# A change to a kernel

A Trainium2 kernel in raw Bass for eight cores. Each change is traced through the code before it is run; then its result is given, and at the end why.

## The inputs

From the reference program:

~~~python
D_MODEL = 2048
BATCH = 8
SEQ = 2048
DEPTH = 1
CHUNK = 128
A_WIDTH = D_MODEL
A_GROUPS = 8
A_GROUP_DIM = A_WIDTH // A_GROUPS
B_HEADS = 8
B_HEAD_DIM = D_MODEL // B_HEADS // 2
B_QK = B_HEADS * 2 * B_HEAD_DIM
B_V = B_HEADS * 2 * B_HEAD_DIM
Q_BLOCK = 128
EPS = 1e-6
SUBLN_EPS = 1e-5
SPLIT_SIZES = (A_WIDTH, A_WIDTH, A_WIDTH, B_QK, B_QK, B_V, B_V, D_MODEL, D_MODEL)
IN_COLS = sum(SPLIT_SIZES)
SPLIT_POINTS = tuple(int(v) for v in np.cumsum(SPLIT_SIZES)[:-1])
def setup_inputs(seed: int = 0) -> dict:
    key = jax.random.key(seed)
    ks = jax.random.split(key, 20)
    f32 = jnp.float32
    L = DEPTH
    nrm = lambda k, shape, s: jax.random.normal(k, shape, f32) * s
    return {
        "x": jax.random.normal(ks[0], (BATCH, SEQ, D_MODEL), f32),
        "c": jax.random.normal(ks[1], (BATCH, D_MODEL), f32),
        "w_ada": nrm(ks[2], (L, D_MODEL, 3 * D_MODEL), 0.5 * D_MODEL ** -0.5),
        "b_ada": nrm(ks[3], (L, 3 * D_MODEL), 0.01),
        "norm_gain": 1.0 + nrm(ks[4], (L, D_MODEL), 0.02),
        "w_in": nrm(ks[5], (L, D_MODEL, IN_COLS), D_MODEL ** -0.5),
        "ln_v_gain": 1.0 + nrm(ks[6], (L, A_WIDTH), 0.02),
        "ln_v_bias": nrm(ks[7], (L, A_WIDTH), 0.01),
        "w_spatial": nrm(ks[8], (L, A_GROUPS, CHUNK, CHUNK), CHUNK ** -0.5),
        "b_spatial": 1.0 + nrm(ks[9], (L, A_GROUPS, CHUNK), 0.02),
        "lambda_q1": nrm(ks[10], (L, B_HEAD_DIM), 0.1),
        "lambda_k1": nrm(ks[11], (L, B_HEAD_DIM), 0.1),
        "lambda_q2": nrm(ks[12], (L, B_HEAD_DIM), 0.1),
        "lambda_k2": nrm(ks[13], (L, B_HEAD_DIM), 0.1),
        "subln_gain": 1.0 + nrm(ks[14], (L, 2 * B_HEAD_DIM), 0.02),
        "w_branch_a": nrm(ks[15], (L, A_WIDTH, D_MODEL), A_WIDTH ** -0.5),
        "w_branch_b": nrm(ks[16], (L, B_V, D_MODEL), B_V ** -0.5),
        "w_out": nrm(ks[17], (L, D_MODEL, D_MODEL), D_MODEL ** -0.5),
        "final_norm_gain": 1.0 + nrm(ks[18], (D_MODEL,), 0.02),
    }
~~~

## The kernel

This version passes the check below. Parts that the changes do not touch are left out, as marked.

~~~python
import math
from contextlib import ExitStack
import numpy as np
import concourse.bass as bass
import concourse.mybir as mybir
from concourse.bass_utils import run_bass_kernel_spmd
F32 = mybir.dt.float32
BF16 = mybir.dt.bfloat16
AF = mybir.ActivationFunctionType
ALU = mybir.AluOpType
AX = mybir.AxisListType
LAM_INIT = 0.8 - 0.6 * math.exp(-0.3 * 0)
EPS = 1e-6
SUBLN_EPS = 1e-5
def build_program(S, D):
    NT = S // 128
    NB = S // 512
    DC = D // 128
    ND = D // 512
    H = D // 256
    G = D // 256
    NR = H * NT
    assert S == 2048 and D == 2048
    nc = bass.Bass("TRN2", target_bir_lowering=False)
    def din(name, shape):
        return nc.dram_tensor(name, list(shape), F32, kind="ExternalInput").ap()
# ... lines 27 to 46 left out
    y = nc.dram_tensor("y", [S, D], F32, kind="ExternalOutput").ap()
    yaT = nc.dram_tensor("yaT", [D, S], BF16, kind="Internal").ap()
    ybT = nc.dram_tensor("ybT", [D, S], BF16, kind="Internal").ap()
    sgT = [nc.dram_tensor("sgT%d" % i, [D, S], BF16, kind="Internal").ap() for i in range(2)]
    mT = nc.dram_tensor("mT", [D, S], BF16, kind="Internal").ap()
# ... lines 52 to 54 left out
    BASE = 16512
    RH = BASE
    RG = RH + 65536
    X = RG + 32768
    C = X + 101728
    def at(name, shape, dt, off):
        return nc.alloc_sbuf_tensor_at(name, list(shape), dt, offset=off)
# ... lines 62 to 64 left out
    dist = at("dist", [128, S], F32, C)
    ident_b = at("ident_b", [128, 128], BF16, C + 8192)
# ... lines 67 to 88 left out
    V = [at("V%d" % i, [128, NT, 256], BF16, X + 8192 * i) for i in range(2)]
    gz = at("gz", [128, NT, 256], BF16, X + 16384)
    Sb = [[at("Sb%d%d" % (i, c), [128, S], F32, X + 24576 + 8192 * (2 * i + c)) for c in range(2)] for i in range(2)]
    Eb = [[t[:].bitcast(BF16) for t in p] for p in Sb]
    wT = [at("wT%d" % i, [128, S], BF16, X + 57344 + 4096 * i) for i in range(2)]
    qT = at("qT", [128, 2, S], BF16, X + 65536)
    kT = [at("kT%d" % i, [128, 2, S], BF16, X + 73728 + 8192 * i) for i in range(2)]
    ybst = [at("ybst%d" % i, [128, 2, 512], BF16, X + 90112 + 2048 * i) for i in range(2)]
    tz = [at("tz%d" % i, [128, 256], F32, X + 94208 + 1024 * i) for i in range(2)]
    zt = [at("zt%d" % i, [128, 256], F32, X + 96256 + 1024 * i) for i in range(2)]
    yn = [at("yn%d" % i, [128, 256], BF16, X + 98304 + 512 * i) for i in range(2)]
# ... lines 100 to 109 left out
    gst = [at("gst%d" % i, [128, S], BF16, X + 73728 + 4096 * i) for i in range(2)]
    gstp = [gst[i // 4][:, (i % 4) * 512:(i % 4 + 1) * 512] for i in range(8)]
    XY = at("XY", [128, NT, D], BF16, X)
# ... lines 113 to 149 left out
    NXO = len(xo)
    KQ = [("K", c, tb) for tb in range(NB) for c in range(2)] + [("Q", c, tb) for tb in range(NB) for c in range(2)]
    groups = []
    for tb in range(NB):
        groups += [("K", 0, 0, tb), ("K", 0, 1, tb), ("Q", 0, 0, tb), ("Q", 0, 1, tb)]
    for s in range(NR):
        h, t = divmod(s, NT)
        for q in range(2):
            if t < 8:
                groups.append(("VZ", h, 0, 2 * t + q))
            elif h + 1 < H:
                kind, c, tb = KQ[2 * (t - 8) + q]
                groups.append((kind, h + 1, c, tb))
            else:
                groups.append(("G", 0) + divmod(2 * (t - 8) + q, NB))
    groups += [("G", 1, jj, tb) for jj in range(4) for tb in range(NB)]
    gnum = {gr: n for n, gr in enumerate(groups)}
    nkq, nvz, ngf = [0], [0], [0]
    for gr in groups:
        nkq.append(nkq[-1] + (gr[0] in ("K", "Q")))
        nvz.append(nvz[-1] + (gr[0] == "VZ"))
        ngf.append(ngf[-1] + (gr[0] == "G"))
    def step_groups(s):
        return list(range(16 + 2 * s, 18 + 2 * s)) if s < NR else []
    piece = {}
    for R in range(NR):
        for c in range(2):
            for b in range((R % NT) // 4 + 1):
                piece[(R, c, b)] = len(piece)
    NP_ = len(piece)
    fill = {}
    for s in range(NR + 4):
        if 0 <= s - 3 < NR:
            fill[("y", s - 3)] = len(fill)
        if 0 <= s - 1 < NR:
            for b in range((s - 1) % NT // 8 + 1):
                fill[("w", s - 1, b)] = len(fill)
    def last_fill(R):
        return fill[("w", R, R % NT // 8)]
    jobs = []
    for h in range(H):
        jobs += [("KQ", h), ("VZ", h)]
    jobs += [("G", 0), ("G", 1)]
    jobs += [("V", i) for i in range(ND)]
    jobs += [("A", i) for i in range(D // 256)]
    jobs += [("G", 2), ("ada", 0), ("G", 3), ("ada", 1), ("G", 4), ("ada", 2), ("G", 5), ("ada", 3), ("G", 6), ("G", 7)]
    jobs += [("M", i) for i in range(D // 256)]
    jobs += [("WO", 0), ("WO", 1)]
    jnum = {j: n for n, j in enumerate(jobs)}
    gjobs = jobs[jnum[("G", 2)]:jnum[("M", 0)]]
    landed = []
    total = [0, 0]
    for n, (kind, i) in enumerate(jobs):
        total[n % 2] += 32 if kind in ("KQ", "VZ", "A", "M") else 16
        landed.append(total[n % 2])
    assert jnum[("WO", 0)] % 2 == 0
    with ExitStack() as g:
        def sem(name):
            return g.enter_context(nc.semaphore(name))
        psall = g.enter_context(nc.psum_tensor("psall", [128, 8, 512], F32))
        ps = [psall[:, i, :] for i in range(8)]
        psb = psall[:].bitcast(BF16)
        s_ring = [sem("ring%d_landed" % i) for i in range(2)]
        s_c1 = sem("first_consts_landed")
# ... lines 214 to 233 left out
        s_kq = sem("kq_copied")
        s_vza = sem("v_copied_z_tanh")
        s_zop = sem("z_silu")
        s_gz = sem("z_gain")
        s_gfa = sem("gate_fill_tanh")
        s_gfd = sem("gate_fill_done")
        s_S = sem("score_sums")
        s_ttr = sem("score_biased")
        s_min = sem("score_row_max")
        s_exp = sem("score_exp")
        s_r = sem("map_ratio")
        s_w = sem("maps_combined")
        s_tb = sem("blocks_transposed")
        s_tev = sem("blocks_copied")
        s_pv = sem("pv_sums")
        s_o2 = sem("o_squares")
        s_pl = sem("o_meansq_pool")
        s_rsl = sem("o_rstd")
        s_y = sem("yb_normed")
        s_ybst = [sem("yb%d_stored" % i) for i in range(2)]
        s_wsp = sem("spatial_landed")
        s_wtri = sem("spatial_masked")
        s_wtr = sem("spatial_transposed")
        s_wcp = sem("spatial_f32")
        s_wcb = sem("spatial_bf16")
        s_wsum = sem("spatial_sums")
# ... lines 260 to 271 left out
        s_gev = sem("g_sigmoid")
        s_gst = [sem("sg%d_stored" % i) for i in range(2)]
        s_gsp = [sem("sgp%d_stored" % i) for i in range(8)]
        s_scB = sem("silu_c_wide")
# ... lines 276 to 313 left out
        def wsrc(w, c0, n):
            return w[:, c0:c0 + n].rearrange("(k p) n -> p k n", p=128)
        def load_slab(pool, n):
# ... lines 317 to 328 left out
            else:
# ... lines 330 to 333 left out
                elif kind == "A":
                    lo, hi = wsrc(w_in, i * 256, 256), wsrc(w_in, 2 * D + i * 256, 256)
                else:
                    lo, hi = wsrc(w_a, i * 256, 256), wsrc(w_b, i * 256, 256)
                pool.dma_start(out=slab[s][:, :, 0:256], in_=lo).then_inc(s_ring[s], 16)
                pool.dma_start(out=slab[s][:, :, 256:512], in_=hi).then_inc(s_ring[s], 16)
        def xbuf(tt):
            return tt % 4 if tt < 8 else 4 + tt % 2
        def xuse(tt):
            return tt // 4 + 1 if tt < 8 else (tt - 8) // 2 + 1
        slopes = [2.0 ** (-8.0 * (i + 1) / H) for i in range(H)]
        qscale = 1.0 / math.sqrt(128.0)
        with nc.Block() as block:
            @block.sync
            def _(sp):
# ... lines 349 to 351 left out
                def load_x(tt):
                    sp.dma_start(out=xt[xbuf(tt)][:], in_=x[tt * 128:(tt + 1) * 128, :]).then_inc(s_xt[xbuf(tt)], 16)
                for k in range(DC):
# ... lines 355 to 358 left out
                    if k == 1:
                        sp.dma_start(out=lvec[:], in_=lamv.partition_broadcast(128)).then_inc(s_c2, 16)
                        sp.dma_start(out=G2h[:], in_=sublng.partition_broadcast(128)).then_inc(s_c2, 16)
                        sp.dma_start(out=dist[:], in_=c_dist).then_inc(s_c2, 16)
                        sp.dma_start(out=lng_s[:], in_=lngT).then_inc(s_c2, 16)
                        sp.dma_start(out=lnb_s[:], in_=lnbT).then_inc(s_c2, 16)
                    if k % 2 == 1:
                        tt = k // 2
                        if tt >= 4:
                            sp.wait_ge(s_xs, tt - 3)
                        load_x(tt)
                sp.wait_ge(s_wcd, DC)
                sp.wait_ge(s_wca, DC)
                for tt in range(8, NT):
                    if tt >= 10:
                        sp.wait_ge(s_xs, tt - 1)
                    load_x(tt)
                for gq in range(NB * H):
                    h, tb = divmod(gq, NB)
                    sp.wait_ge(s_tev, fill[("y", 4 * gq + 3)] + 1)
                    sp.dma_start(out=ybT[h * 256:(h + 1) * 256, tb * 512:(tb + 1) * 512].rearrange("(e p) t -> p e t", p=128),
                                 in_=ybst[gq % 2][:]).then_inc(s_ybst[gq % 2], 16)
                    if gq in (NB * H - 3, NB * H - 2):
                        for n_ in (0, 1) if gq == NB * H - 3 else (2, 3):
                            sp.wait_ge(s_gfd, 4 * (n_ + 1))
                            sp.dma_start(out=sgT[0][n_ * 128:(n_ + 1) * 128, :], in_=gst[n_ % 2][:]).then_inc(s_gst[n_ % 2], 16)
                sp.wait_ge(s_S, NP_)
                sp.dma_start(out=wtmp[:], in_=w_sp.rearrange("g t s -> t g s")).then_inc(s_wsp, 16)
                sp.dma_start(out=tril[:], in_=c_tril).then_inc(s_wsp, 16)
                sp.dma_start(out=ident_f[:], in_=c_ident).then_inc(s_wsp, 16)
                sp.dma_start(out=BSt[:], in_=b_sp.partition_broadcast(128)).then_inc(s_wsp, 16)
                for n_ in range(4, 8):
                    sp.wait_ge(s_gfd, 4 * (n_ + 1))
                    sp.dma_start(out=sgT[0][n_ * 128:(n_ + 1) * 128, :], in_=gst[n_ % 2][:]).then_inc(s_gst[n_ % 2], 16)
                for c in range(DC):
                    sp.wait_ge(s_uzd, 12 * (c + 1))
                    sp.dma_start(out=yaT[c * 128:(c + 1) * 128, :], in_=yst[c % 2][:]).then_inc(s_yast[c % 2], 16)
                sp.dma_start(out=gate_bc[:], in_=b_adaG.partition_broadcast(128)).then_inc(s_gb0, 16)
# ... lines 397 to 400 left out
                for n_ in range(8, 28):
                    sp.wait_ge(s_gev, 4 * (n_ - 7))
                    f_, r_ = divmod(n_, DC)
                    sp.dma_start(out=sgT[f_][r_ * 128:(r_ + 1) * 128, :], in_=gst[n_ % 2][:]).then_inc(s_gst[n_ % 2], 16)
                for i in range(2):
                    sp.wait_ge(s_ybst[i], 16 * (NB * H // 2))
                for tb in range(NB):
                    for jj in range(4):
                        q = 4 * tb + jj
                        r_ = 12 + jj
                        sp.wait_ge(s_gev, 80 + q + 1)
                        sp.dma_start(out=sgT[1][r_ * 128:(r_ + 1) * 128, tb * 512:(tb + 1) * 512],
                                     in_=gstp[q % 8]).then_inc(s_gsp[q % 8], 16)
                    sp.dma_start(out=yb_s[tb][:], in_=ybTv[:, :, tb * 512:(tb + 1) * 512]).then_inc(s_yl[tb], 16)
                for i in range(2):
                    sp.wait_ge(s_gst[i], 16 * 14)
                stores = []
                for hh in range(2 * DC):
                    n_, hf = divmod(hh, 2)
                    if hh == 24:
                        for i in range(8):
# ... lines 422 to 424 left out
                    for f2 in range(2):
                        sp.dma_start(out=sg_s[f2][hh % 2][:], in_=sgT[f2][n_ * 128:(n_ + 1) * 128, hf * 1024:(hf + 1) * 1024]
                                     ).then_inc(s_sg[hh % 2], 16)
                    if hf == 1 and n_ >= 1:
                        for tb in range(1, NB):
                            q = 3 * (n_ - 1) + tb - 1
# ... lines 431 to 438 left out
                def load_xo(tt):
                    sp.dma_start(out=xo[tt % NXO][:], in_=x[tt * 128:(tt + 1) * 128, :]).then_inc(s_xo[tt % NXO], 16)
                def store_y(tt):
                    sp.wait_ge(s_on, tt + 1)
                    sp.dma_start(out=y[tt * 128:(tt + 1) * 128, :], in_=xo[tt % NXO][:]).then_inc(s_yo[tt % NXO], 16)
# ... lines 444 to 461 left out
            def _(pool):
                load_slab(pool, 0)
                pool.dma_start(out=ident_b[:], in_=c_ident).then_inc(s_idb, 16)
                pool.wait_ge(s_mh, 1)
                for tt in range(NT):
# ... lines 467 to 471 left out
                def gain(n):
                    m = nvz[n]
                    kind, h, _z, tt = groups[n]
                    pool.wait_ge(s_zop, m + 1)
                    if h:
                        pool.wait_ge(s_y, NT * (h - 1) + tt + 1)
                    pool.tensor_tensor(out=gz[:, tt, :], in0=zt[m % 2][:], in1=G2h[:], op=ALU.mult).then_inc(s_gz, 1)
                pool.wait_ge(s_lam, 5)
                for s in range(NR + 2):
# ... lines 481 to 488 left out
                    R = s - 2
# ... lines 490 to 510 left out
                for i in range(2):
                    pool.wait_ge(s_gst[i], 16 * 14)
                for n_ in range(DC):
                    if n_ % 2 == 0:
# ... lines 515 to 532 left out
                def residual(u, tt, cb):
                    pool.wait_ge(s_xo[tt % NXO], 16 * (tt // NXO + 1))
                    pool.wait_ge(s_tm, u + 1)
                    pool.tensor_tensor(out=xo[tt % NXO][:, cb * 512:(cb + 1) * 512], in0=xo[tt % NXO][:, cb * 512:(cb + 1) * 512],
                                       in1=tm[u % 2][:], op=ALU.add).then_inc(s_res, 1)
                def out_rstd(tt):
                    pool.wait_ge(s_ovar, tt + 1)
                    pool.tensor_tensor(out=r2[:, tt:tt + 1], in0=v2[:, tt:tt + 1], in1=mhalf[:, 0:1], op=ALU.pow).then_inc(s_ors, 1)
# ... lines 541 to 549 left out
            def _(pe):
# ... lines 551 to 571 left out
                def project(n):
                    gr = groups[n]
                    kind = gr[0]
                    if n >= 2:
                        was = groups[n - 2][0]
                        if was == "VZ":
                            pe.wait_ge(s_zop, nvz[n - 2] + 1)
                        elif was == "G":
                            pe.wait_ge(s_gfa, ngf[n - 2] + 1)
                        else:
                            pe.wait_ge(s_kq, nkq[n - 2] + 1)
                    j = jnum[("KQ", gr[1])] if kind in ("K", "Q") else jnum[(kind, gr[1])]
                    pe.wait_ge(s_ring[j % 2], landed[j])
                    sl = slab[j % 2]
                    p_ = ps[n % 2]
                    for k in range(DC):
                        if kind == "VZ":
                            tb, r = divmod(gr[3], 4)
                            ins = pe.matmul(p_, lhsT=hT[:, tb, k, r * 128:(r + 1) * 128], rhs=sl[:, k, :],
                                            start=(k == 0), stop=(k == DC - 1))
                        else:
                            off = {"Q": 0, "K": 256, "G": 0}[kind] + gr[2] * 128
                            ins = pe.matmul(p_, lhsT=sl[:, k, off:off + 128], rhs=hT[:, gr[3], k, :],
                                            start=(k == 0), stop=(k == DC - 1))
                        if k == DC - 1:
                            ins.then_inc(s_pg, 1)
                        yield
# ... lines 599 to 601 left out
                for tb in range(NB):
# ... lines 603 to 605 left out
                    for q in range(4):
                        for i, _m in enumerate(project(4 * tb + q)):
                            if i % 4 == 3 and tb + 1 < NB:
                                quad(nq)
                                nq += 1
                def scores(R, c, b):
                    h, tt = divmod(R, NT)
                    p = piece[(R, c, b)]
                    n = min(512, (tt + 1) * 128 - 512 * b)
                    if b == 0 and c == 0:
                        need = max(gnum[("Q", h, 1, tt // 4)], gnum[("K", h, 1, tt // 4)])
                        pe.wait_ge(s_kq, nkq[need] + 1)
                    if p >= 3:
                        pe.wait_ge(s_ttr, p - 2)
                    pe.matmul(ps[2 + p % 3][:, 0:n], lhsT=qT[:, c, tt * 128:(tt + 1) * 128],
                              rhs=kT[h % 2][:, c, 512 * b:512 * b + n], start=True, stop=True).then_inc(s_S, 1)
                def turn_w(R):
                    tt = R % NT
                    pe.wait_ge(s_w, R + 1)
                    for b in range(tt // 8 + 1):
                        u = fill[("w", R, b)]
                        if u >= 2:
                            pe.wait_ge(s_tev, u - 1)
                        for j in range(8 * b, min(8 * b + 8, tt + 1)):
                            ins = pe.transpose(psb[:, 5 + u % 2, (j % 8) * 128:(j % 8 + 1) * 128],
                                               Eb[R % 2][0][:, j * 128:(j + 1) * 128], ident_b[:])
                        ins.then_inc(s_tb, 1)
                def weigh(R):
                    h, tt = divmod(R, NT)
                    pe.wait_ge(s_tev, last_fill(R) + 1)
                    pe.wait_ge(s_vza, NT * h + tt + 1)
                    if R >= 1:
                        pe.wait_ge(s_y, R)
                    for j in range(tt + 1):
                        ins = pe.matmul(ps[7][:, 0:256], lhsT=wT[R % 2][:, j * 128:(j + 1) * 128], rhs=V[h % 2][:, j, :],
                                        start=(j == 0), stop=(j == tt))
                    ins.then_inc(s_pv, 1)
                def turn_y(R):
                    u = fill[("y", R)]
                    pe.wait_ge(s_y, R + 1)
                    pe.wait_ge(s_tev, u - 1)
                    for e2 in range(2):
                        ins = pe.transpose(psb[:, 5 + u % 2, e2 * 128:(e2 + 1) * 128], yn[R % 2][:, e2 * 128:(e2 + 1) * 128], ident_b[:])
                    ins.then_inc(s_tb, 1)
                pe.wait_ge(s_c2, 5 * 16)
                for s in range(NR + 4):
                    ns = step_groups(s)
                    run = iter([m for n in ns for m in (n,) * 1])
                    gens = [project(n) for n in ns]
                    for slot in range(8):
                        c, b = divmod(slot, 4)
                        if s < NR and b <= (s % NT) // 4:
                            scores(s, c, b)
                        if slot == 1 and 0 <= s - 3 < NR:
                            turn_y(s - 3)
                        if slot == 3 and 0 <= s - 2 < NR:
                            weigh(s - 2)
                        if slot == 6 and 0 <= s - 1 < NR:
                            turn_w(s - 1)
                        if gens:
                            for _m in range(4):
                                next(gens[slot // 4], None)
                    for gn in gens:
                        for _m in gn:
                            pass
                    if NR <= s < NR + 4:
                        for n in range(gnum[("G", 1, s - NR, 0)], gnum[("G", 1, s - NR, 0)] + 4):
                            for _m in project(n):
                                pass
                pe.wait_ge(s_gfa, 32)
                pe.wait_ge(s_tev, len(fill))
                for i in range(ND):
                    n = jnum[("V", i)]
                    pe.wait_ge(s_ring[n % 2], landed[n])
                    for tt in range(NT):
                        gq = i * NT + tt
                        if gq >= 6:
                            pe.wait_ge(s_vev, gq - 5)
                        for k in range(DC):
                            ins = pe.matmul(ps[gq % 6], lhsT=hT[:, tt // 4, k, (tt % 4) * 128:(tt % 4 + 1) * 128],
                                            rhs=slab[n % 2][:, k, :], start=(k == 0), stop=(k == DC - 1))
                        ins.then_inc(s_vmm, 1)
                        if gq == 4:
# ... lines 689 to 701 left out
                def uz_bank(it, q):
                    gq = 6 * it + q
                    if gq >= 8:
                        it0, q0 = divmod(gq - 8, 6)
                        if q0 < 4:
                            pe.wait_ge(s_uza, 4 * it0 + q0 + 1)
                        else:
                            pe.wait_ge(s_uzd, 6 * it0 + 3 * (q0 - 4) + 1)
                    return ps[gq % 8]
                for c in range(DC):
                    i, ci = divmod(c, 2)
                    n = jnum[("A", i)]
                    pe.wait_ge(s_ring[n % 2], landed[n])
                    for hf in range(2):
                        it = 2 * c + hf
                        for q in range(4):
                            off = ci * 128 + (256 if q >= 2 else 0)
                            p_ = uz_bank(it, q)
                            for k in range(DC):
# ... lines 721 to 781 left out
                def output(u, tt, cb):
                    if u >= 8:
                        pe.wait_ge(s_tm, u - 7)
                    for k in range(DC):
                        ins = pe.matmul(ps[u % 8], lhsT=m_s[tt // 4][:, k, (tt % 4) * 128:(tt % 4 + 1) * 128],
                                        rhs=wo_s[cb][:, k, :], start=(k == 0), stop=(k == DC - 1))
                    ins.then_inc(s_omm, 1)
# ... lines 789 to 801 left out
            def _(act):
                act.wait_ge(s_c1, 3 * 16)
                act.activation(out=scb[:], in_=cs[:], func=AF.Silu).then_inc(s_scb, 1)
                def square(tt):
                    act.wait_ge(s_xt[xbuf(tt)], 16 * xuse(tt))
                    act.activation(out=xs_all[:, tt, :], in_=xt[xbuf(tt)][:], func=AF.Square,
                                   accum_out=ss[:, tt:tt + 1]).then_inc(s_sq, 1)
                for k in range(DC):
                    act.wait_ge(s_wch[k % 4], 16 * (k // 4 + 1))
                    if k >= 2:
                        act.wait_ge(s_ada, k - 1)
                    act.activation(out=wbf[k % 2][:, D:2 * D], in_=wch[k % 4][:, D:2 * D], func=AF.Copy).then_inc(s_wca, 1)
                    if k % 2 == 1:
                        square(k // 2)
                    if k == 3:
                        act.wait_ge(s_lam, 2)
                        act.activation(out=ld[:, 2:4], in_=ld[:, 0:2], func=AF.Exp).then_inc(s_lexp, 1)
                def h_odd(n):
                    tb, k = divmod(n, DC)
                    act.wait_ge(s_tp, n + 1)
                    act.activation(out=hT[:, tb, k, :], in_=psb[:, 2 + n % 4, 0:512], func=AF.Identity,
                                   scale=Acoef[:, k:k + 1], bias=modT[:, k:k + 1]).then_inc(s_ha, 1)
                def evac(n):
                    kind = groups[n][0]
                    p_ = ps[n % 2]
                    if kind == "VZ":
                        _k, h, _z, tt = groups[n]
                        m = nvz[n]
                        if m >= 2:
                            act.wait_ge(s_zop, m - 1)
                        act.wait_ge(s_pg, n + 1)
                        act.activation(out=V[h % 2][:, tt, :], in_=p_[:, 0:256], func=AF.Copy)
                        act.activation(out=tz[m % 2][:], in_=p_[:, 256:512], func=AF.Tanh, scale=0.5).then_inc(s_vza, 1)
                    elif kind == "G":
                        m = ngf[n]
                        if m >= 2:
                            act.wait_ge(s_gfd, m - 1)
                        act.wait_ge(s_pg, n + 1)
                        act.activation(out=gft[m % 2][:], in_=p_, func=AF.Tanh, scale=0.5).then_inc(s_gfa, 1)
                    else:
                        _k, h, c, tb = groups[n]
                        act.wait_ge(s_pg, n + 1)
                        if kind == "K":
                            act.activation(out=kT[h % 2][:, c, tb * 512:(tb + 1) * 512], in_=p_, func=AF.Copy).then_inc(s_kq, 1)
                        else:
                            act.activation(out=qT[:, c, tb * 512:(tb + 1) * 512], in_=p_, func=AF.Copy,
                                           scale=-qscale).then_inc(s_kq, 1)
                act.wait_ge(s_mod, 2)
# ... lines 850 to 856 left out
                            h_odd(nq + 2)
                            nq += 4
                        evac(4 * tb + q)
                        if tb < 2:
                            square(8 + 4 * tb + q)
                def exponent(R, c):
                    tt = R % NT
                    n = (tt + 1) * 128
                    i = R % 2
                    act.wait_ge(s_min, 2 * R + c + 1)
                    act.activation(out=Eb[i][c][:, 0:n], in_=Sb[i][c][:, 0:n], func=AF.Exp, scale=-1.0,
                                   bias=nm[:, i, c:c + 1], accum_out=lsum[:, i, c:c + 1]).then_inc(s_exp, 1)
                def copy_y(R):
                    u = fill[("y", R)]
                    gq = R // 4
                    if R % 4 == 0 and gq >= 2:
                        act.wait_ge(s_ybst[gq % 2], 16 * (gq // 2))
                    act.wait_ge(s_tb, u + 1)
                    act.activation(out=ybst[gq % 2][:, :, (R % 4) * 128:(R % 4 + 1) * 128],
                                   in_=psb[:, 5 + u % 2, 0:256].rearrange("p (e t) -> p e t", e=2), func=AF.Copy).then_inc(s_tev, 1)
                def copy_w(R):
                    tt = R % NT
                    for b in range(tt // 8 + 1):
                        u = fill[("w", R, b)]
                        n = min(1024, (tt + 1) * 128 - 1024 * b)
                        if R >= 2 and b == 0:
                            act.wait_ge(s_pv, R - 1)
                        act.wait_ge(s_tb, u + 1)
                        act.activation(out=wT[R % 2][:, 1024 * b:1024 * b + n], in_=psb[:, 5 + u % 2, 0:n], func=AF.Copy).then_inc(s_tev, 1)
                def o_square(R):
                    i = R % 2
                    act.wait_ge(s_pv, R + 1)
                    act.activation(out=sqj[:], in_=ps[7][:, 0:256], func=AF.Square, scale=rl[:, i, 0:1],
                                   accum_out=ssq[:, i:i + 1]).then_inc(s_o2, 1)
                for s in range(NR + 4):
                    ns = step_groups(s)
                    if 0 <= s - 1 < NR:
                        exponent(s - 1, 1)
                    if 0 <= s - 3 < NR:
                        copy_y(s - 3)
                    if ns:
                        evac(ns[0])
                    if s < NR:
                        exponent(s, 0)
                    if 0 <= s - 2 < NR:
                        o_square(s - 2)
                    if 0 <= s - 1 < NR:
                        copy_w(s - 1)
                    if ns:
                        evac(ns[1])
                    if s >= NR:
                        n0 = gnum[("G", 1, s - NR, 0)]
                        for n in range(n0, n0 + 4):
                            evac(n)
                act.wait_ge(s_y, NR)
                act.wait_ge(s_gfd, 32)
                def v_square(tt):
                    act.wait_ge(s_vev, (ND - 1) * NT + tt + 1)
                    if tt:
                        act.wait_ge(s_gsq, tt)
                    act.activation(out=junk[:], in_=XY[:, tt, :], func=AF.Square, accum_out=gsq[:, tt:tt + 1]).then_inc(s_gsq, 1)
                for i in range(2):
                    act.wait_ge(s_ybst[i], 16 * (NB * H // 2))
                for i in range(ND):
                    for tt in range(NT):
                        gq = i * NT + tt
                        act.wait_ge(s_vmm, gq + 1)
                        act.activation(out=XY[:, tt, i * 512:(i + 1) * 512], in_=ps[gq % 6], func=AF.Gelu_apprx_tanh,
                                       accum_out=gsum[:, tt * ND + i:tt * ND + i + 1]).then_inc(s_vev, 1)
                        if i == 0 and tt in (6, 7):
                            q = tt - 6
                            act.wait_ge(s_wcp, q + 1)
                            act.activation(out=wsT[:, 4 * q:4 * q + 4, :], in_=ps[6 + q].rearrange("p (g t) -> p g t", g=4),
                                           func=AF.Copy).then_inc(s_wcb, 1)
                        if i == ND - 1 and tt >= 1:
                            v_square(tt - 1)
                v_square(NT - 1)
                for it in range(2 * DC):
                    for q in range(4):
# ... lines 936 to 938 left out
                        if q < 2:
                            if it:
                                act.wait_ge(s_uzd, 6 * (it - 1) + 3 * j + 3)
                            act.activation(out=gu[j][:], in_=p_, func=AF.Gelu_apprx_tanh).then_inc(s_uza, 1)
                        else:
                            act.activation(out=sz[j][:], in_=p_, func=AF.Silu).then_inc(s_uza, 1)
                for i in range(2):
                    act.wait_ge(s_gst[i], 16 * 4)
                for gq in range(96):
                    if gq < 80:
                        n_, tb = 8 + gq // 4, gq % 4
                        if tb == 0:
                            act.wait_ge(s_gst[n_ % 2], 16 * (n_ // 2))
                        dst = gst[n_ % 2][:, tb * 512:(tb + 1) * 512]
                    else:
                        q = gq - 80
                        if q == 0:
                            for i in range(2):
                                act.wait_ge(s_gst[i], 16 * 14)
                        if q >= 8:
                            act.wait_ge(s_gsp[q % 8], 16)
                        dst = gstp[q % 8]
                    act.wait_ge(s_gmm, gq + 1)
                    act.activation(out=dst, in_=ps[gq % 7], func=AF.Sigmoid).then_inc(s_gev, 1)
                for tt in range(NT):
                    act.wait_ge(s_res, ND * (tt + 1) if tt >= 4 else 13 + tt)
                    if tt:
                        act.wait_ge(s_osq, tt)
                    act.activation(out=junk2[:], in_=xo[tt % NXO][:], func=AF.Square, accum_out=s2[:, tt:tt + 1]).then_inc(s_osq, 1)
            @block.vector
            def _(dve):
                dve.memset(mhalf[:], -0.5).then_inc(s_mh, 1)
                def scale_x(tt):
                    dve.wait_ge(s_sq, tt + 1)
                    dve.tensor_scalar(out=ss[:, tt:tt + 1], in0=ss[:, tt:tt + 1], scalar1=1.0 / D, scalar2=EPS,
                                      op0=ALU.mult, op1=ALU.add).then_inc(s_var, 1)
                    dve.wait_ge(s_rstd, tt + 1)
                    dve.tensor_scalar(out=xs_all[:, tt, :], in0=xt[xbuf(tt)][:], scalar1=rstd[:, tt:tt + 1],
                                      scalar2=None, op0=ALU.mult).then_inc(s_xs, 1)
                for k in range(DC):
# ... lines 979 to 981 left out
                    dve.tensor_copy(out=wbf[k % 2][:, 0:D], in_=wch[k % 4][:, 0:D]).then_inc(s_wcd, 1)
                    if k % 2 == 0 and k >= 2:
                        scale_x(k // 2 - 1)
                    if k == 2:
# ... lines 986 to 1008 left out
                def h_even(n):
                    tb, k = divmod(n, DC)
                    dve.wait_ge(s_tp, n + 1)
                    dve.tensor_scalar(out=hT[:, tb, k, :], in0=psb[:, 2 + n % 4, 0:512], scalar1=Acoef[:, k:k + 1],
                                      scalar2=modT[:, k:k + 1], op0=ALU.mult, op1=ALU.add).then_inc(s_hd, 1)
                for n in range(0, DC, 2):
                    h_even(n)
                for tb in range(NB - 1):
                    nq = DC * (tb + 1)
                    for q in range(4):
                        h_even(nq)
                        h_even(nq + 2)
                        nq += 4
                        if tb < 2:
                            scale_x(8 + 4 * tb + q)
                def bias_max(R, c):
                    h, tt = divmod(R, NT)
                    i = R % 2
                    if c == 0 and R >= 2:
                        dve.wait_ge(s_tb, last_fill(R - 2) + 1)
                    for b in range(tt // 4 + 1):
                        p = piece[(R, c, b)]
                        n = min(512, (tt + 1) * 128 - 512 * b)
                        x0 = 512 * b - 128 * tt + S - 128
                        dve.wait_ge(s_S, p + 1)
                        dve.scalar_tensor_tensor(
                            out=Sb[i][c][:, 512 * b:512 * b + n], in0=dist[:, x0:x0 + n], scalar=slopes[h], in1=ps[2 + p % 3][:, 0:n],
                            op0=ALU.mult, op1=ALU.add).then_inc(s_ttr, 1)
                    dve.wait_ge(s_ttr, p + 1)
                    dve.tensor_reduce(out=nm[:, i, c:c + 1], in_=Sb[i][c][:, 0:(tt + 1) * 128], axis=AX.X,
                                      op=ALU.min).then_inc(s_min, 1)
                def combine(R):
                    n = (R % NT + 1) * 128
                    i = R % 2
                    dve.wait_ge(s_exp, 2 * R + 2)
                    dve.reciprocal(out=rl[:, i, :], in_=lsum[:, i, :]).then_inc(s_r, 1)
                    dve.wait_ge(s_r, 2 * R + 1)
                    dve.scalar_tensor_tensor(out=rr[:, i:i + 1], in0=rl[:, i, 1:2], scalar=neglam[:, 0:1], in1=lsum[:, i, 0:1],
                                             op0=ALU.mult, op1=ALU.mult).then_inc(s_r, 1)
                    dve.wait_ge(s_r, 2 * R + 2)
                    dve.scalar_tensor_tensor(out=Eb[i][0][:, 0:n], in0=Eb[i][1][:, 0:n], scalar=rr[:, i:i + 1], in1=Eb[i][0][:, 0:n],
                                             op0=ALU.mult, op1=ALU.add).then_inc(s_w, 1)
                def finish(n):
                    m = nvz[n]
# ... lines 1053 to 1058 left out
                    elif groups[n][0] == "G":
                        _k, sl, jj, tb = groups[n]
                        m = ngf[n]
                        n_ = 4 * sl + jj
                        dve.wait_ge(s_gfa, m + 1)
                        if tb == 0 and n_ >= 2:
                            dve.wait_ge(s_gst[n_ % 2], 16 * (n_ // 2))
                        dve.tensor_scalar(out=gst[n_ % 2][:, tb * 512:(tb + 1) * 512], in0=gft[m % 2][:], scalar1=0.5, scalar2=0.5,
                                          op0=ALU.mult, op1=ALU.add).then_inc(s_gfd, 1)
                def normed(R):
                    h, tt = divmod(R, NT)
                    i = R % 2
                    dve.wait_ge(s_rsl, R + 1)
                    dve.wait_ge(s_gz, R + 1)
                    if R >= 2:
                        dve.wait_ge(s_tb, fill[("y", R - 2)] + 1)
                    dve.scalar_tensor_tensor(out=yn[i][:], in0=ps[7][:, 0:256], scalar=rsl[:, i:i + 1], in1=gz[:, tt, :],
                                             op0=ALU.mult, op1=ALU.mult).then_inc(s_y, 1)
                dve.wait_ge(s_lam, 5)
                for s in range(NR + 4):
                    if s < NR:
                        bias_max(s, 0)
                    for n in step_groups(s - 1)[1:] if s else []:
                        finish(n)
                    if 0 <= s - 1 < NR:
                        combine(s - 1)
                    if s < NR:
                        bias_max(s, 1)
# ... lines 1087 to 1164 left out
                def gated(u, cb):
                    if u >= 2:
                        dve.wait_ge(s_res, u - 1)
                    dve.wait_ge(s_omm, u + 1)
                    dve.tensor_tensor(out=tm[u % 2][:], in0=ps[u % 8], in1=gate_bc[:, cb * 512:(cb + 1) * 512],
                                      op=ALU.mult).then_inc(s_tm, 1)
                def out_norm(tt):
                    dve.wait_ge(s_osq, tt + 1)
                    dve.tensor_scalar(out=v2[:, tt:tt + 1], in0=s2[:, tt:tt + 1], scalar1=1.0 / D, scalar2=EPS,
                                      op0=ALU.mult, op1=ALU.add).then_inc(s_ovar, 1)
                    dve.wait_ge(s_ors, tt + 1)
                    dve.scalar_tensor_tensor(out=xo[tt % NXO][:], in0=xo[tt % NXO][:], scalar=r2[:, tt:tt + 1], in1=fng_bc[:],
                                             op0=ALU.mult, op1=ALU.mult).then_inc(s_on, 1)
# ... lines 1178 to 1188 left out
def _consts():
    ident = np.eye(128, dtype=np.float32)
    tril = np.tril(np.ones((128, 128), dtype=np.float32))
    p = np.arange(128)[:, None]
    xx = np.arange(2048)[None, :] - 1920
    dist = np.where(xx <= p, (p - xx).astype(np.float32), np.float32(1e30)).astype(np.float32)
    return ident, tril, dist
def make_in_maps(inp, S, D):
    B = inp["x"].shape[0]
    f = lambda a: np.ascontiguousarray(np.asarray(a, dtype=np.float32))
    colT = lambda v: f(np.asarray(v).reshape(-1, 128).T)
    ident, tril, dist = _consts()
# ... lines 1201 to 1220 left out
_CACHE = {}
def kernel(**inputs):
    x = np.asarray(inputs["x"])
    B, S, D = x.shape
    key = (S, D)
    if key not in _CACHE:
        _CACHE[key] = build_program(S, D)
    nc = _CACHE[key]
    in_maps = make_in_maps(inputs, S, D)
    res = run_bass_kernel_spmd(nc, in_maps, core_ids=list(range(B)))
    return np.stack([np.asarray(r["y"], dtype=np.float32) for r in res.results], axis=0)
~~~

## The check

Each version is built for the chip and then run in the instruction-level simulator with its race detector on. The run must end, and the outputs must be finite and agree with the reference within bounds. A version can fail by a data race, a semaphore race, a deadlock, NaN or inf, wrong values, a read of memory that it has not written, or a refusal by the build. The simulator fills memory that was never written with NaN and refuses most reads of bytes that still belong to an earlier tile.

## Change 1, to the kernel above

~~~diff
--- before.py
+++ after.py
@@ -177,15 +177,7 @@
             for b in range((R % NT) // 4 + 1):
                 piece[(R, c, b)] = len(piece)
     NP_ = len(piece)
-    fill = {}
-    for s in range(NR + 4):
-        if 0 <= s - 3 < NR:
-            fill[("y", s - 3)] = len(fill)
-        if 0 <= s - 1 < NR:
-            for b in range((s - 1) % NT // 8 + 1):
-                fill[("w", s - 1, b)] = len(fill)
-    def last_fill(R):
-        return fill[("w", R, R % NT // 8)]
+    NSB = 5
     jobs = []
     for h in range(H):
         jobs += [("KQ", h), ("VZ", h)]
@@ -243,8 +235,8 @@
         s_exp = sem("score_exp")
         s_r = sem("map_ratio")
         s_w = sem("maps_combined")
-        s_tb = sem("blocks_transposed")
-        s_tev = sem("blocks_copied")
+        s_wt = [sem("w%d_turned" % i) for i in range(2)]
+        s_yt = [sem("y%d_turned" % i) for i in range(2)]
         s_pv = sem("pv_sums")
         s_o2 = sem("o_squares")
         s_pl = sem("o_meansq_pool")
@@ -373,15 +365,35 @@
                     if tt >= 10:
                         sp.wait_ge(s_xs, tt - 1)
                     load_x(tt)
-                for gq in range(NB * H):
-                    h, tb = divmod(gq, NB)
-                    sp.wait_ge(s_tev, fill[("y", 4 * gq + 3)] + 1)
-                    sp.dma_start(out=ybT[h * 256:(h + 1) * 256, tb * 512:(tb + 1) * 512].rearrange("(e p) t -> p e t", p=128),
-                                 in_=ybst[gq % 2][:]).then_inc(s_ybst[gq % 2], 16)
-                    if gq in (NB * H - 3, NB * H - 2):
-                        for n_ in (0, 1) if gq == NB * H - 3 else (2, 3):
-                            sp.wait_ge(s_gfd, 4 * (n_ + 1))
-                            sp.dma_start(out=sgT[0][n_ * 128:(n_ + 1) * 128, :], in_=gst[n_ % 2][:]).then_inc(s_gst[n_ % 2], 16)
+                for s in range(NR + 2):
+                    R = s
+                    if R < NR:
+                        n = (R % NT + 1) * 128
+                        sp.wait_ge(s_w, R + 1)
+                        if R >= 2:
+                            sp.wait_ge(s_pv, R - 1)
+                        sp.dma_start_transpose(out=wT[R % 2][:, 0:n].rearrange("p (j t) -> p j t", t=128),
+                                               in_=Eb[R % 2][0][:, 0:n]).then_inc(s_wt[R % 2], 16)
+                    R = s - 1
+                    if 0 <= R < NR:
+                        gq = R // 4
+                        sp.wait_ge(s_y, R + 1)
+                        if R % 4 == 0 and gq >= 2:
+                            sp.wait_ge(s_ybst[gq % 2], 16 * (gq // 2))
+                        sp.dma_start_transpose(out=ybst[gq % 2][:, :, (R % 4) * 128:(R % 4 + 1) * 128],
+                                               in_=yn[R % 2][:]).then_inc(s_yt[R % 2], 16)
+                    R = s - 2
+                    if R >= 0 and R % 4 == 3:
+                        gq = R // 4
+                        h, tb = divmod(gq, NB)
+                        for i in range(2):
+                            sp.wait_ge(s_yt[i], 32 * (gq + 1))
+                        sp.dma_start(out=ybT[h * 256:(h + 1) * 256, tb * 512:(tb + 1) * 512].rearrange("(e p) t -> p e t", p=128),
+                                     in_=ybst[gq % 2][:]).then_inc(s_ybst[gq % 2], 16)
+                    if s in range(NR - 6, NR + 2, 2):
+                        n_ = (s - NR + 6) // 2
+                        sp.wait_ge(s_gfd, 4 * (n_ + 1))
+                        sp.dma_start(out=sgT[0][n_ * 128:(n_ + 1) * 128, :], in_=gst[n_ % 2][:]).then_inc(s_gst[n_ % 2], 16)
                 sp.wait_ge(s_S, NP_)
                 sp.dma_start(out=wtmp[:], in_=w_sp.rearrange("g t s -> t g s")).then_inc(s_wsp, 16)
                 sp.dma_start(out=tril[:], in_=c_tril).then_inc(s_wsp, 16)
@@ -615,24 +627,13 @@
                     if b == 0 and c == 0:
                         need = max(gnum[("Q", h, 1, tt // 4)], gnum[("K", h, 1, tt // 4)])
                         pe.wait_ge(s_kq, nkq[need] + 1)
-                    if p >= 3:
-                        pe.wait_ge(s_ttr, p - 2)
-                    pe.matmul(ps[2 + p % 3][:, 0:n], lhsT=qT[:, c, tt * 128:(tt + 1) * 128],
+                    if p >= NSB:
+                        pe.wait_ge(s_ttr, p - NSB + 1)
+                    pe.matmul(ps[2 + p % NSB][:, 0:n], lhsT=qT[:, c, tt * 128:(tt + 1) * 128],
                               rhs=kT[h % 2][:, c, 512 * b:512 * b + n], start=True, stop=True).then_inc(s_S, 1)
-                def turn_w(R):
-                    tt = R % NT
-                    pe.wait_ge(s_w, R + 1)
-                    for b in range(tt // 8 + 1):
-                        u = fill[("w", R, b)]
-                        if u >= 2:
-                            pe.wait_ge(s_tev, u - 1)
-                        for j in range(8 * b, min(8 * b + 8, tt + 1)):
-                            ins = pe.transpose(psb[:, 5 + u % 2, (j % 8) * 128:(j % 8 + 1) * 128],
-                                               Eb[R % 2][0][:, j * 128:(j + 1) * 128], ident_b[:])
-                        ins.then_inc(s_tb, 1)
                 def weigh(R):
                     h, tt = divmod(R, NT)
-                    pe.wait_ge(s_tev, last_fill(R) + 1)
+                    pe.wait_ge(s_wt[R % 2], 16 * (R // 2 + 1))
                     pe.wait_ge(s_vza, NT * h + tt + 1)
                     if R >= 1:
                         pe.wait_ge(s_y, R)
@@ -640,13 +641,6 @@
                         ins = pe.matmul(ps[7][:, 0:256], lhsT=wT[R % 2][:, j * 128:(j + 1) * 128], rhs=V[h % 2][:, j, :],
                                         start=(j == 0), stop=(j == tt))
                     ins.then_inc(s_pv, 1)
-                def turn_y(R):
-                    u = fill[("y", R)]
-                    pe.wait_ge(s_y, R + 1)
-                    pe.wait_ge(s_tev, u - 1)
-                    for e2 in range(2):
-                        ins = pe.transpose(psb[:, 5 + u % 2, e2 * 128:(e2 + 1) * 128], yn[R % 2][:, e2 * 128:(e2 + 1) * 128], ident_b[:])
-                    ins.then_inc(s_tb, 1)
                 pe.wait_ge(s_c2, 5 * 16)
                 for s in range(NR + 4):
                     ns = step_groups(s)
@@ -656,12 +650,8 @@
                         c, b = divmod(slot, 4)
                         if s < NR and b <= (s % NT) // 4:
                             scores(s, c, b)
-                        if slot == 1 and 0 <= s - 3 < NR:
-                            turn_y(s - 3)
                         if slot == 3 and 0 <= s - 2 < NR:
                             weigh(s - 2)
-                        if slot == 6 and 0 <= s - 1 < NR:
-                            turn_w(s - 1)
                         if gens:
                             for _m in range(4):
                                 next(gens[slot // 4], None)
@@ -673,7 +663,8 @@
                             for _m in project(n):
                                 pass
                 pe.wait_ge(s_gfa, 32)
-                pe.wait_ge(s_tev, len(fill))
+                pe.wait_ge(s_ttr, NP_)
+                pe.wait_ge(s_y, NR)
                 for i in range(ND):
                     n = jnum[("V", i)]
                     pe.wait_ge(s_ring[n % 2], landed[n])
@@ -866,23 +857,6 @@
                     act.wait_ge(s_min, 2 * R + c + 1)
                     act.activation(out=Eb[i][c][:, 0:n], in_=Sb[i][c][:, 0:n], func=AF.Exp, scale=-1.0,
                                    bias=nm[:, i, c:c + 1], accum_out=lsum[:, i, c:c + 1]).then_inc(s_exp, 1)
-                def copy_y(R):
-                    u = fill[("y", R)]
-                    gq = R // 4
-                    if R % 4 == 0 and gq >= 2:
-                        act.wait_ge(s_ybst[gq % 2], 16 * (gq // 2))
-                    act.wait_ge(s_tb, u + 1)
-                    act.activation(out=ybst[gq % 2][:, :, (R % 4) * 128:(R % 4 + 1) * 128],
-                                   in_=psb[:, 5 + u % 2, 0:256].rearrange("p (e t) -> p e t", e=2), func=AF.Copy).then_inc(s_tev, 1)
-                def copy_w(R):
-                    tt = R % NT
-                    for b in range(tt // 8 + 1):
-                        u = fill[("w", R, b)]
-                        n = min(1024, (tt + 1) * 128 - 1024 * b)
-                        if R >= 2 and b == 0:
-                            act.wait_ge(s_pv, R - 1)
-                        act.wait_ge(s_tb, u + 1)
-                        act.activation(out=wT[R % 2][:, 1024 * b:1024 * b + n], in_=psb[:, 5 + u % 2, 0:n], func=AF.Copy).then_inc(s_tev, 1)
                 def o_square(R):
                     i = R % 2
                     act.wait_ge(s_pv, R + 1)
@@ -892,16 +866,12 @@
                     ns = step_groups(s)
                     if 0 <= s - 1 < NR:
                         exponent(s - 1, 1)
-                    if 0 <= s - 3 < NR:
-                        copy_y(s - 3)
                     if ns:
                         evac(ns[0])
                     if s < NR:
                         exponent(s, 0)
                     if 0 <= s - 2 < NR:
                         o_square(s - 2)
-                    if 0 <= s - 1 < NR:
-                        copy_w(s - 1)
                     if ns:
                         evac(ns[1])
                     if s >= NR:
@@ -1025,14 +995,14 @@
                     h, tt = divmod(R, NT)
                     i = R % 2
                     if c == 0 and R >= 2:
-                        dve.wait_ge(s_tb, last_fill(R - 2) + 1)
+                        dve.wait_ge(s_wt[i], 16 * (R // 2))
                     for b in range(tt // 4 + 1):
                         p = piece[(R, c, b)]
                         n = min(512, (tt + 1) * 128 - 512 * b)
                         x0 = 512 * b - 128 * tt + S - 128
                         dve.wait_ge(s_S, p + 1)
                         dve.scalar_tensor_tensor(
-                            out=Sb[i][c][:, 512 * b:512 * b + n], in0=dist[:, x0:x0 + n], scalar=slopes[h], in1=ps[2 + p % 3][:, 0:n],
+                            out=Sb[i][c][:, 512 * b:512 * b + n], in0=dist[:, x0:x0 + n], scalar=slopes[h], in1=ps[2 + p % NSB][:, 0:n],
                             op0=ALU.mult, op1=ALU.add).then_inc(s_ttr, 1)
                     dve.wait_ge(s_ttr, p + 1)
                     dve.tensor_reduce(out=nm[:, i, c:c + 1], in_=Sb[i][c][:, 0:(tt + 1) * 128], axis=AX.X,
@@ -1071,7 +1041,7 @@
                     dve.wait_ge(s_rsl, R + 1)
                     dve.wait_ge(s_gz, R + 1)
                     if R >= 2:
-                        dve.wait_ge(s_tb, fill[("y", R - 2)] + 1)
+                        dve.wait_ge(s_yt[i], 16 * (R // 2))
                     dve.scalar_tensor_tensor(out=yn[i][:], in0=ps[7][:, 0:256], scalar=rsl[:, i:i + 1], in1=gz[:, tt, :],
                                              op0=ALU.mult, op1=ALU.mult).then_inc(s_y, 1)
                 dve.wait_ge(s_lam, 5)
~~~

### Trace

1. Hunks in order.
- `fill` and `last_fill` go; `NSB = 5`.
- `s_tb` and `s_tev` become `s_wt[2]` and `s_yt[2]`.
- SP: a loop over `NR + 2` trips with DMA transposes Eb to wT and yn to ybst, the ybT stores, and gate stores 0 to 3.
- PE: score banks become `2 + p % NSB` (2 to 6); `turn_w` and `turn_y` go; `weigh` waits on `s_wt`; the waits before the V phase change.
- ACT: `copy_y` and `copy_w` go.
- DVE: `bias_max` and `normed` wait on `s_wt` and `s_yt`, and the score bank index changes.

2. Score banks. `scores` writes `ps[2 + p % NSB]` after `s_ttr >= p - 4`. For p = 5 that is 1, so piece 0 has been read from bank 2; for p = 7 it is 3, so piece 2 has left bank 4. `bias_max` reads the same index. Banks 0 and 1 stay with projection and 7 with `weigh`. Do prologue readers still hold banks 2 to 6? The prologue rotates `psb[:, 2 + n % 4]`, banks 2 to 5, and scores begin after 16 projections over all four hT blocks. The exact hT waits are left out. Bank 5 is first hit by p = 3 in step 1, and bank 6 by p = 4 in step 2. The old transposes entered 5 and 6 in steps 1 and 2 too, so no bank is taken a step earlier.

3. Transpose operands. Source `Eb[R % 2][0][:, 0:n]` is bf16, 128 partitions, n = 128 to 2048; destination wT viewed as [128, n/128, 128]. The removed code put block j transposed at `wT[:, j*128:(j+1)*128]`, which is that view. For y, a [128, 256] source fills [128, 2, 128] in ybst, as the old copy did with e. The Trainium skill's DMA page asks for HWDGE, an SBUF destination, 2-byte data, partitions in multiples of 16 and 32-byte alignment. X = 16512 + 98304 = 114816 = 3588 × 32; wT, yn and ybst offsets and the 256-byte column steps keep this. How the builder orders a 3-D output is not printed; the shapes fit only one natural reading.

4. Could two transposes corrupt each other? The Trainium skill limits that hazard to different descriptor streams. All printed transposes are issued from SP; the printed Pool loads are plain copies. One stream remains.

5. wT and Eb. For R = 0, SP waits `s_w >= 1`, then raises `s_wt[0]` to 16; `weigh(0)` waits 16. For R = 2, SP waits `s_pv >= 1`, so `weigh(0)` has read wT[0], and `weigh(2)` waits 32. For R = 127, `s_pv >= 126`, and `weigh` waits 16 × 64 = 1024 on `s_wt[1]`. On the source side, `bias_max(2, 0)` waits `s_wt[0] >= 16`, `bias_max(3, 0)` waits `s_wt[1] >= 16`, and `bias_max(127, 0)` waits 1008, which is 63 odd transposes. Eb is overwritten only after it has been read. Two transposes never increment one `s_wt` together, because R + 2 is issued after `weigh(R)`, which needed the full count.

6. yn, ybst and the store count. `normed(R)` waits `s_yt[i] >= 16*(R//2)`: 16 at R = 2, 1008 at R = 127. The store for gq waits `32*(gq + 1)` on both parities: two rows of each parity per group. In trip s = 4gq + 5, y(4gq + 4) is issued before that wait. Can its early increments stand in for y(4gq + 2)? It is issued after `s_y >= 4gq + 5`, hence after `normed(4gq + 4)`, which waited `s_yt[0] >= 32*(gq + 1)`. The earlier row had fully landed. On parity 1 nothing newer than y(4gq + 3) is in flight. The count is sound.

7. ybst reuse. At R = 8, gq = 2, SP waits `s_ybst[0] >= 16`, the store of gq 0 from trip 5. The last store comes at s = 129 for gq = 31; each `s_ybst` ends at 256, the value ACT and SP later expect.

8. Progress in the middle. DVE step s opens with `bias_max(s, 0)`, needing w(s - 2). SP reaches that after y(s - 4), which needs `normed(s - 4)`. Where `normed` is called is left out. The passing PE waited for `normed(s - 3)` in slot 1, ahead of the c = 1 scores that `bias_max(s, 1)` needs, and the calls not printed follow `bias_max(s, 1)`; so `normed(s - 3)` belongs to step s - 1 or earlier, and `normed(s - 4)` to s - 2 or earlier. `combine(s - 2)` is in step s - 1 and `weigh(s - 4)` in PE step s - 2. No cycle forms. `weigh(s - 2)` in slot 3 needs the same trip s - 2, already reachable.

9. Progress at the tail. Gate stores n_ = 0 to 3 sit at s = 122, 124, 126, 128. `finish` for n_ = 2, first group in step 124, needs store 0 from trip 122, whose `combine(122)` is in DVE step 123. For n_ = 3 (step 126), store 1 from trip 124 needs `combine(124)` in step 125. For n_ = 4 (step 128), store 2 from trip 126 needs `combine(126)` in 127 and `normed(125)`, by step 127.

10. For n_ = 5 (PE step 129), store 3 comes in trip 128 behind `sp.wait_ge(s_y, 128)`, which is `normed(127)`. Does DVE run `normed(127)` before `finish` of n_ = 5? If `finish` stood first in DVE step 129, it would wait for `s_gst[1] >= 32`, SP for `normed(127)`, and DVE would never reach it. The DVE tail is left out. On the printed side, ACT puts `o_square(s - 2)` before the evacuations of step s >= NR, and PE puts `weigh` before those projections; `normed` is naturally placed likewise. This is an ordering that the old store position, at gq = 30, did not need. It remains open, with the neighbours favouring safety.

11. Removed waits before the next phase. PE now waits `s_gfa >= 32` (banks 0, 1), `s_ttr >= NP_` (2 to 6) and `s_y >= NR` (7). `s_y` follows `s_rsl`, hence also the square's read of bank 7. ACT's XY covers 65536 bytes, the old V, gz, Sb and wT; its `s_y >= NR` implies `weigh(127)`, and `weigh(126)` before it, hence both last w transposes landed. yn and ybst outlive that, and ACT's `s_ybst` waits cover the y transposes. SP's spatial loads follow its own `s_yt` waits, which imply all weighing is done, at least what `s_tev` implied.

12. K, Q and V evacuation never depended on the removed copies: `s_pg` comes after scores in PE order, and the skill states matmuls complete in program order. The c = 0 scores precede the end of the first projection and the c = 1 scores that of the second, so qT's last block stays safe.

13. Weighing: no certain fault appears. The riskiest new access is the transpose into wT, closed by `sp.wait_ge(s_pv, R - 1)` before it and `pe.wait_ge(s_wt[R % 2], 16 * (R // 2 + 1))` after it. What is left is the unseen tail order of step 10, a possible deadlock, and then the builder's acceptance of the 3-D transpose output. The forecast is a pass.

Verdict before the run: it passes the check (chance of passing: 75 in 100).

### Result

The version passed the check. It also gave the right result on a Trainium2 chip.

## Why change 1 passed

A near version deadlocked:

~~~text
DeadlockException: Deadlock detected!
simulate(): machine quiescent with 5 timeline(s) still parked — deadlock:
  Core 0: SP waits for DVE, DVE waits for SP.
  Core 0: SP is stuck at I-979 (EventSemaphore, just before kernel.py:396): gate_fill_done (Sem136) is 7 and must be >= 8. DVE I-26891 (TensorScalarPtr, kernel.py:1036) would add 1, but comes 12 instructions after I-26879, where DVE is stuck; 24 more instructions would add to it.
[cut]
~~~

From that version to this one:

~~~diff
--- before.py
+++ after.py
@@ -391,8 +391,8 @@
                         sp.dma_start(out=ybT[h * 256:(h + 1) * 256, tb * 512:(tb + 1) * 512].rearrange("(e p) t -> p e t", p=128),
                                      in_=ybst[gq % 2][:]).then_inc(s_ybst[gq % 2], 16)
-                        if gq in (NB * H - 3, NB * H - 2):
-                            for n_ in (0, 1) if gq == NB * H - 3 else (2, 3):
-                                sp.wait_ge(s_gfd, 4 * (n_ + 1))
-                                sp.dma_start(out=sgT[0][n_ * 128:(n_ + 1) * 128, :], in_=gst[n_ % 2][:]).then_inc(s_gst[n_ % 2], 16)
+                    if s in range(NR - 6, NR + 2, 2):
+                        n_ = (s - NR + 6) // 2
+                        sp.wait_ge(s_gfd, 4 * (n_ + 1))
+                        sp.dma_start(out=sgT[0][n_ * 128:(n_ + 1) * 128, :], in_=gst[n_ % 2][:]).then_inc(s_gst[n_ % 2], 16)
                 sp.wait_ge(s_S, NP_)
                 sp.dma_start(out=wtmp[:], in_=w_sp.rearrange("g t s -> t g s")).then_inc(s_wsp, 16)
~~~

SP now issues the transposes that DVE needs, so any wait on DVE in SP's loop can close a ring. The easiest place to break is `sp.wait_ge(s_gfd, 4 * (n_ + 1))`. What keeps it open is `if s in range(NR - 6, NR + 2, 2)`: trips 122, 124, 126 and 128 for `n_` 0 to 3.

Gate `n_` ends with the second group of step 121 + 2`n_`. The DVE loop finishes that group one step later, after `bias_max(s, 0)`. For gates 0 to 2 that needs the w transpose of two rows earlier: row 120, 122 or 124, issued in an SP trip before the store. Step 128, which finishes gate 3, has no `bias_max`; the last one, in step 127, needs row 125, issued in trip 125 and so before the store in trip 128.

The near version put gates 0 and 1 in trip 121 (`gq` 29). Count 8 comes in DVE step 124, after `bias_max(124, 0)`, whose `dve.wait_ge(s_wt[i], 16 * (R // 2))` asks 992. Without row 122 only 976 can arrive, and SP issues row 122 in trip 122. The message shows SP held at `gate_fill_done` 7 of 8 and the SP–DVE ring. It does not name DVE's semaphore; `s_wt[0]` is likely. The rule, that a wait must not precede on its queue what its satisfier needs, comes from the code and the message.

The trace in hindsight. The forecast was right. Steps 8 to 10 come closest to the decisive point, by asking whether SP's order can hold DVE. They test DVE's `s_gst` waits and the `normed` order, but never set SP's own `s_gfd` counts 4, 8, 12 and 16 against DVE steps 122, 124, 126 and 128, the test that separates this version from the near one. Step 13 names the wT transpose as riskiest instead. Step 2 rested on left-out hT waits, step 8 on an inferred place for `normed`, step 10 on the unseen DVE tail. The result settles the tail doubt of step 10 and the builder's acceptance of the 3-D transpose output.

To carry over. When work moves onto a DMA-issuing queue that also holds waits for the engine consuming that work, find for each wait the consumer's step that raises the count. Then check that every transfer which that step needs before it raises the count is issued before the wait.
